# A change to a kernel

A Trainium2 kernel in raw Bass. Each change is traced through the code before it is run; then its result is given, and at the end why.

## The inputs

From the reference program:

~~~python
D_MODEL = 1024
BATCH = 1
SEQ = 1024
DEPTH = 1
HEAD_DIM = 64
N_HEADS_A = 8
N_HEADS_B = 4
N_HEADS_MEM = 4
W_A = N_HEADS_A * HEAD_DIM
W_B = N_HEADS_B * HEAD_DIM
W_M = N_HEADS_MEM * HEAD_DIM
MIX_WIDTH = W_A + W_B + W_M
DILATED_PATTERNS = ((128, 1), (512, 4), (2048, 16))
N_IDX_HEADS = 8
IDX_DIM = 64
TOPK_MAX = 256
N_MEM = 256
Q_BLOCK = 128
RMS_EPS = 1e-6
SPLIT_SIZES = (W_A, W_A, W_A, W_B, HEAD_DIM, HEAD_DIM, W_M, MIX_WIDTH,
               N_IDX_HEADS * IDX_DIM, IDX_DIM, N_IDX_HEADS)
IN_COLS = W_A * 3 + W_B + 2 * HEAD_DIM + W_M + MIX_WIDTH + N_IDX_HEADS * IDX_DIM + IDX_DIM + N_IDX_HEADS
kernel_name = "hybrid_dilated_dsa_memory_block"
_drawn_inputs = setup_inputs
def setup_inputs(seed: int = 0) -> dict:
    key = jax.random.key(seed)
    ks = jax.random.split(key, 8)
    f32 = jnp.float32
    x = jax.random.normal(ks[0], (BATCH, SEQ, D_MODEL), f32)
    mem = jax.random.normal(ks[1], (BATCH, N_MEM, D_MODEL), f32)
    g_in = 1.0 + 0.01 * jax.random.normal(ks[2], (DEPTH, D_MODEL), f32)
    g_mem = 1.0 + 0.01 * jax.random.normal(ks[3], (DEPTH, D_MODEL), f32)
    w_in = jax.random.normal(ks[4], (DEPTH, D_MODEL, IN_COLS), f32) * (D_MODEL ** -0.5)
    w_mem_kv = jax.random.normal(ks[5], (DEPTH, D_MODEL, 2 * W_M), f32) * (D_MODEL ** -0.5)
    w_out = jax.random.normal(ks[6], (DEPTH, MIX_WIDTH, D_MODEL), f32) * (MIX_WIDTH ** -0.5)
    g_final = 1.0 + 0.01 * jax.random.normal(ks[7], (D_MODEL,), f32)
    return {"x": x, "mem": mem, "g_in": g_in, "g_mem": g_mem, "w_in": w_in,
            "w_mem_kv": w_mem_kv, "w_out": w_out, "g_final": g_final}
def setup_inputs(seed=0):
    import zlib
    import numpy as np
    out = dict(_drawn_inputs(seed))
    spreads = {}
    factors = {'g_in': 4.214, 'g_mem': 8.0, 'g_final': 5.722}
    for name, (base, spread) in spreads.items():
        noise = np.random.default_rng([zlib.crc32(name.encode()), seed]).standard_normal(out[name].shape)
        drawn = base * np.exp(spread * noise) if base else spread * noise
        out[name] = __import__('jax').numpy.asarray(drawn.astype(out[name].dtype))
    for name, factor in factors.items():
        out[name] = (out[name] * factor).astype(out[name].dtype)
    return out
~~~

## The kernel

This version passes the check below. Parts that the changes do not touch are left out, as marked.

~~~python
import math
from contextlib import ExitStack
import numpy as np
import concourse.bass as bass
from concourse import mybir
F32 = mybir.dt.float32
F32R = mybir.dt.float32r
ALU = mybir.AluOpType
ACT = mybir.ActivationFunctionType
AX_X = mybir.AxisListType.X
P = 128
T = 1024
D = 1024
KD = D // P
NT = T // P
N_MEM = 256
MT = N_MEM // P
DH = 64
HALF = 512
H_A, H_B, H_M, H_I = 8, 4, 4, 8
# ... lines 21 to 33 left out
PAIRS = [("M", 0, 6), ("A", 0, 0), ("A", 1, 1), ("A", 2, 2), ("A", 3, 3), ("B", 0, 4), ("B", 1, 5), ("M", 1, 7)]
# ... lines 35 to 37 left out
def w_tiles():
    def q_tile(p):
        g, j, _ = PAIRS[p]
# ... lines 41 to 56 left out
W_TILES = w_tiles()
W_OF = {(what, p): n for n, (what, p, _) in enumerate(W_TILES)}
N_W = len(W_TILES)
PRE_W = W_OF["q", 0] + 1
# ... lines 61 to 66 left out
ENDING = {0: (("gate", NP - 2), 0), 1: (("q", NP - 1), 0), 3: (("gate", NP - 2), 1), 5: (("q", NP - 1), 1)}
LAST_GATE_AT = [(NP - 3, 4), (NP - 3, 5)]
def width(w):
    return sum(n for _, n in W_TILES[w][2])
# ... lines 71 to 84 left out
def projection_of_step(s):
    p, i = pair_of_step(s)
    if p == NP - 2:
        kind, b = ENDING.get(i, (None, None))
# ... lines 89 to 114 left out
SHARED_ROW = 3
# ... lines 116 to 168 left out
def choice_plan():
    stream = [(n, slot) for n in range(len(IDX_TILES)) for slot in range(PORTIONS)]
    portions, settled, reaches, s = {}, {}, {}, 1
    while stream:
        for place, room in enumerate(choice_room(s)):
# ... lines 174 to 176 left out
            while stream and room > 0:
# ... lines 178 to 180 left out
                assert slot <= HALVINGS or n - 1 not in settled.values() or s > max(settled)
# ... lines 182 to 188 left out
def idx_schedule(uses):
    out = []
    for j in range(PAIRS_I):
        if j + 1 < PAIRS_I:
# ... lines 193 to 200 stand in the diff
            if n >= head - 1 and (n - head + 1) % each == each - 1 and len(units) > kept:
                out.append(("unit", units.pop(0), None))
        out += [("unit", u, None) for u in units]
    return out
def build_program(nc, x, mem, g_in, g_mem, w_in, w_mem, w_out, g_final, dist_tab, a_tab, out):
    with ExitStack() as ctx:
        def sb(name, shape, dt=F32):
            return ctx.enter_context(nc.sbuf_tensor(name, shape, dt))
        def sem(name):
            return ctx.enter_context(nc.semaphore(name))
# ... lines 211 to 214 left out
        qk = sb("qk", [P, 8, T], F32R)
        kk_b = sb("kk_b", [P, 2, T], F32R)
        v_sb = sb("v_sb", [P, 2, NT, P])
        vT = sb("vT", [P, HALF])
        gate = sb("gate", [P, T])
        v_b = sb("v_b", [P, NT, DH])
        w_i = sb("w_i", [P, NT, H_I])
        bias = sb("bias", [P, 2, T])
        prob = sb("prob", [P, 2, 2, T])
        probT = sb("probT", [P, 2, 2, 4, P])
# ... lines 225 to 229 left out
        linv = sb("linv", [P, 4, 2, DH])
# ... lines 231 to 238 left out
        stat = sb("stat", [P, 5, MT + NT])
        g_rows = sb("g_rows", [2 * KD, P])
        g_cols = sb("g_cols", [P, 2 * KD])
        rungs = sb("rungs", [P, 2, HALVINGS + 1])
        km = sb("km", [P, 2, 2, N_MEM], F32R)
        v_m = sb("v_m", [P, MT, 2 * P])
        q_i = qk[:, :, :]
        kk_i = kk_b[:, :, :]
        w_raws = [w_raw[:, :, :], gate[:, :].rearrange("p (k m) -> p k m", k=KD)]
# ... lines 248 to 256 stand in the diff
                  w_raw[:, :, :].rearrange("p k m -> p (k m)")]
        y_rows = [dist[:, :], gate[:, :], bias[:, 0, :], bias[:, 1, :]] + [idx[:, T * r:T * r + T] for r in range(4)]
        gf_row = wo_raw[4]
        sq_junk = qk[:, 0, :]
        mixed = [wo_raw[r][:, 0:(NP - 2) * P].rearrange("p (q t) -> p q t", q=NP - 2) for r in MIXED_ROOM]
        def wo_chunk(split, n):
            at = HALF * (n // 4)
            return split[:, 2 * (n % 4):2 * (n % 4) + 2, at:at + HALF]
        def wo_half(split, n, b):
            at = HALF * (n // 4)
            return split[:, 2 * (n % 4) + b, at:at + HALF]
        s_ps = [ctx.enter_context(nc.psum_tensor(f"s_ps{a}", [P, T], F32)) for a in range(2)]
# ... lines 269 to 271 left out
        o_ps = ctx.enter_context(nc.psum_tensor("o_ps", [P, HALF], F32))
        j_ps = ctx.enter_context(nc.psum_tensor("j_ps", [P, HALF], F32))
        sums_bank = s_ps[1][:, HALF:T]
        turn_banks = [s_ps[0][:, 0:HALF], s_ps[0][:, HALF:T], s_ps[1][:, 0:HALF], s_ps[1][:, HALF:T],
                      pt_ps[0][:, :, :].rearrange("p a b -> p (a b)"), pt_ps[1][:, :, :].rearrange("p a b -> p (a b)")]
        x_in = [sem(f"x_in{r}") for r in range(MT + NT)]
        rows_in = sem("rows_in")
# ... lines 279 to 285 stand in the diff
        squares_ready = sem("squares_ready")
        var_ready = sem("var_ready")
        root_ready = sem("root_ready")
        x_ready = sem("x_ready")
        x_scaled = sem("x_scaled")
# ... lines 291 to 297 stand in the diff
        w_hi_ready = sem("w_hi_ready")
        w_lo_ready = sem("w_lo_ready")
        j_done = sem("j_done")
# ... lines 301 to 351 left out
        mem_t = mem.rearrange("b (t p) d -> (b t) p d", p=P)
        w_k = w_in.rearrange("l (k p) c -> (l p) k c", p=P)
        wm_k = w_mem.rearrange("l (k p) c -> (l p) k c", p=P)
# ... lines 355 to 359 left out
            return dist[:, T - P * (i + 1):T]
        def x_slice(i):
# ... lines 362 to 371 stand in the diff
        use_number = {u: m for m, u in enumerate(uses)}
        key_uses = [m for m, (kind, w, _) in enumerate(uses) if kind == "w" and W_TILES[w][0] in ("kIwI", "kvB")]
        bank_ids = []
        for m, (kind, _, _) in enumerate(uses):
            if m < n_pre:
                bank_ids.append(2 if kind == "wturn" else sum(b < 2 for b in bank_ids) % 2)
            else:
                s = steps_of_uses[m - n_pre]
                bank_ids.append(3 if key_tiles(s) <= 4 and s % 2 == 0 else 0)
        def bank_of(m):
            return [j_ps[:, :], o_ps[:, :], turn_banks[4], s_ps[0][:, HALF:T]][bank_ids[m]]
        def first_token(m):
            kind, w, b = uses[m]
            return FIRST_TOPK * P if kind == "w" and W_TILES[w][0] == "qI" and b == 0 else 0
        def out_bank(t, b):
            return s_ps[0][:, HALF:T] if (t, b) in LENT_OUT else j_ps[:, :]
        def is_split(m):
            kind, w, _ = uses[m]
            if kind == "w":
                return W_TILES[w][0] in ("kIwI", "qI", "k", "kvB", "q")
            return kind == "mem" and w < 2
# ... lines 393 to 400 left out
        def projected(w):
            return use_number[("w", w, 1)] + 1
# ... lines 403 to 406 left out
        def _(sp):
# ... lines 408 to 415 left out
                        .then_inc(w_second_in if w == 1 else w_in_sem, 16)
                    at += n
# ... lines 418 to 443 stand in the diff
                while next_w < min(w, N_W):
                    load_w(next_w)
                    next_w += 1
            def store_mixed(p, g):
                cut = slice(HALF * g, HALF * g + HALF)
                sp.wait_ge(og_ready, 2 * p + g + 1)
                sp.wait_ge(linv_used, evened(p, g))
                sp.dma_start(mixed_dram[p][:, cut], gates(p)[:, cut]).then_inc(og_stored[g], 16)
# ... lines 452 to 532 left out
        def _(pool):
# ... lines 534 to 556 left out
            def part_lo(s):
# ... lines 558 to 560 left out
                pool.tensor_tensor(qk[:, PART_SLOT[p] + 1, tokens], gates(p)[:, tokens],
                                   qk[:, PART_SLOT[p], tokens].bitcast(F32), ALU.subtract).then_inc(part_lo_ready, 1)
            pool.wait_ge(x_ready, NT // 2 - 1)
# ... lines 564 to 569 left out
            for s in range(STEPS):
# ... lines 571 to 580 left out
                if s in SETTLED_AT:
# ... lines 582 to 584 left out
                    pool.tensor_scalar(x_slice(t), picked[:, P * (t + 1) - 1::-1], -2e38, BIG,
                                       ALU.is_le, ALU.mult).then_inc(half_mask, 1)
# ... lines 587 to 600 left out
            part_lo(STEPS)
            pool.wait_ge(ysq_ready, SHARED_ROW + 1)
# ... lines 603 to 609 stand in the diff
                if squares[0]:
                    act.wait_ge(squares_ready, squares[0])
                squares[0] += 1
                act.activation(junk, x_raw[r], ACT.Square, accum_out=stat[:, 0, r:r + 1]).then_inc(squares_ready, 1)
            roots = [0]
            def root(a, b):
                act.wait_ge(var_ready, roots[0] + 1)
                roots[0] += 1
                act.activation(stat[:, 2, a:b], stat[:, 1, a:b], ACT.Sqrt).then_inc(root_ready, 1)
            def split_hi(w):
                if w == 1:
                    act.wait_ge(w_second_in, 16)
                else:
                    act.wait_ge(w_in_sem, 16 * sum(len(W_TILES[q][2]) for q in range(w + 1) if q != 1))
                if w >= 2:
                    act.wait_ge(j_done, projected(w - 2))
                n = width(w)
                act.activation(w_hl[:, w % 2, 0, :, 0:n], raw_of(w)[:, :, 0:n], ACT.Copy).then_inc(w_hi_ready, 1)
            def copy_keys(m):
                b = uses[m][2]
                cut = slice(HALF * b, HALF * b + HALF)
                act.wait_ge(j_free, m + 1)
                act.activation(kk_b[DH:P, 0, cut], kk_b[0:DH, 0, cut].bitcast(F32), ACT.Copy).then_inc(k_copied, 1)
            def evacuate(m):
                kind, w, b = uses[m]
                bank = bank_of(m)
                act.wait_ge(j_done, m + 1)
                cut = slice(HALF * b, HALF * b + HALF)
# ... lines 638 to 645 left out
                else:
                    what, p, _ = W_TILES[w]
                    if what in ("v", "kvB") and b == 1:
                        act.wait_ge(v_turned, v_turns_before(p, 1))
                    if what in ("kIwI", "kvB"):
# ... lines 651 to 653 left out
                        last = act.activation(dst, bank[DH:DH + n, :], ACT.Copy)
                    elif what == "qI":
                        at = first_token(m)
                        cut = slice(HALF * b + at, HALF * b + HALF)
                        act.activation(q_i[0:DH, 2 * p, cut], bank[0:DH, at:], ACT.Copy, scale=DH ** -0.5)
                        last = act.activation(q_i[DH:P, 2 * p + 1, cut], bank[DH:P, at:], ACT.Copy, scale=DH ** -0.5)
                    elif what == "k":
                        last = act.activation(qk[:, K_SLOT[p % 2], cut], bank[:, :], ACT.Copy)
                    elif what == "v":
                        last = act.activation(vT[:, :], bank[:, :], ACT.Copy)
                    elif what == "q" and PAIRS[p][0] != "B":
                        last = act.activation(qk[:, Q_SLOT[p], cut], bank[:, :], ACT.Copy, scale=query_scale(p, 0))
                    elif what == "q":
                        for a in range(2):
                            rows = slice(DH * a, DH * a + DH)
                            last = act.activation(qk[rows, Q_SLOT[p], cut], bank[rows, :], ACT.Copy,
                                                  scale=query_scale(p, a))
                    else:
                        if p == NP - 1:
                            act.wait_ge(pv_done, CHUNK0[(NP - 3) * NT])
                        elif p >= 1:
# ... lines 675 to 681 stand in the diff
                    act.activation(gates(W_TILES[w][1]), gates(W_TILES[w][1]), ACT.Silu).then_inc(gate_ready, 1)
            def high(v):
                half, k = v // KD, v % KD
                act.wait_ge(turned, v + 1)
# ... lines 686 to 731 stand in the diff
                    act.wait_ge(idx_scored, n + 1)
                    if n >= 4:
                        act.wait_ge(idx_added, n - 3)
                    keys = P * (i + 1)
                    act.activation(relu[n % 4][:, 0:keys], idx_ps[n % 3][:, 0:keys], ACT.Relu).then_inc(relu_ready, 1)
                elif k == KD - 1:
# ... lines 738 to 750 stand in the diff
                    act.wait_ge(out_done, 2 * (n - 1))
                act.activation(w_hl[:, n % 2, 0, 0:NP - 2, :], mixed[n % 2], ACT.Copy).then_inc(mix_hi_ready, 1)
            def part_hi(s):
                p, g = PART_AT[s]
                tokens = slice(HALF * g, HALF * g + HALF)
                act.wait_ge(og_ready, 2 * p + g + 1)
                act.wait_ge(linv_used, evened(p, g))
                act.activation(qk[:, PART_SLOT[p], tokens], gates(p)[:, tokens], ACT.Copy).then_inc(part_hi_ready, 1)
            def square_row(t):
# ... lines 760 to 765 left out
                act.activation(sq_junk, y_rows[t], ACT.Square, accum_out=stat[:, 0, t:t + 1]).then_inc(ysq_ready, 1)
            def y_root(n, a, b):
                act.wait_ge(yvar_ready, n + 1)
                act.activation(stat[:, 2, a:b], stat[:, 1, a:b], ACT.Sqrt).then_inc(yroot_ready, 1)
            next_w = PRE_W + 2
            def copy_probT(s, c):
# ... lines 772 to 776 left out
                act.activation(probT[:, g % 2, 0, 0:n, :], pt_ps[0][:, 0:n, :], ACT.Copy).then_inc(pt_ready[0], 1)
            def keep_values(p, b):
# ... lines 779 to 781 left out
                act.activation(dst, pt_ps[0][:, :, 0:n], ACT.Copy).then_inc(v_kept, 1)
# ... lines 783 to 789 left out
            for s in range(STEPS + 1):
# ... lines 791 to 801 left out
                if s < STEPS:
# ... lines 803 to 810 left out
                    for n in wo_of_step(s):
                        act.wait_ge(wo_in[WO_ROOM[n]], 16 * (len(rooms_before(n)) + 1))
                        act.wait_ge(j_done, use_number["w", N_W - 1, n // 4] + 1)
                        act.activation(wo_chunk(wo_hi, n), wo_raw[WO_ROOM[n]].rearrange("p (b c) -> p b c", b=2),
                                       ACT.Copy).then_inc(wo_hi_ready, 1)
# ... lines 816 to 819 left out
                if s in MIX_AT and s <= STEPS - NT:
                    act.wait_ge(j_done, projected(N_W - 1))
# ... lines 822 to 835 left out
            act.activation(y_rows[SHARED_ROW], y_rows[SHARED_ROW], ACT.Copy,
                           scale=stat[:, 3, SHARED_ROW:SHARED_ROW + 1]).then_inc(y_scaled, 1)
            y_root(2, LAST_ROWS[0], NT)
        @block.vector
        def _(dve):
# ... lines 841 to 845 left out
            def variance(a, b, ready):
                dve.tensor_scalar(stat[:, 1, a:b], stat[:, 0, a:b], 1.0 / D, EPS, ALU.mult, ALU.add).then_inc(ready, 1)
            def inverse_root(a, b):
                v, r, y, t = (stat[:, n, a:b] for n in range(1, 5))
                link(dve.reciprocal(y, r))
                link(dve.scalar_tensor_tensor(out=t, in0=y, scalar=-0.5, in1=y, op0=ALU.mult, op1=ALU.mult))
                link(dve.scalar_tensor_tensor(out=t, in0=t, scalar=1.0, in1=v, op0=ALU.mult, op1=ALU.mult))
                link(dve.scalar_tensor_tensor(out=y, in0=t, scalar=1.5, in1=y, op0=ALU.add, op1=ALU.mult))
            def low(v):
                half, k = v // KD, v % KD
                dve.wait_ge(hi_ready, v + 1)
                at = (slice(None), k, slice(HALF * half, HALF * half + HALF))
# ... lines 858 to 864 stand in the diff
                link(dve.tensor_tensor_reduce(junk, x_raw[r][:, 0:HALF], x_raw[r][:, 0:HALF], 1.0, 0.0,
                                              ALU.mult, ALU.add, partial))
                link(dve.tensor_tensor_reduce(junk, x_raw[r][:, HALF:D], x_raw[r][:, HALF:D], 1.0, 0.0,
                                              ALU.mult, ALU.add, stat[:, 0, r:r + 1]))
                link(dve.scalar_tensor_tensor(out=stat[:, 0, r:r + 1], in0=stat[:, 0, r:r + 1], scalar=1.0, in1=partial,
                                              op0=ALU.mult, op1=ALU.add))
            chains = [0]
            def begin_chain(a, b, squared):
                dve.wait_ge(squares_ready, squared)
                variance(a, b, var_ready)
            def end_chain(a, b):
                chains[0] += 1
                dve.wait_ge(root_ready, chains[0] + 1)
                inverse_root(a, b)
# ... lines 879 to 904 stand in the diff
                if kind == "mem":
                    dve.wait_ge(j_free, m + 1)
                    dve.scalar_tensor_tensor(out=km[:, w, 1, :], in0=bank[:, 0:N_MEM], scalar=1.0,
                                             in1=km[:, w, 0, :].bitcast(F32), op0=ALU.mult,
                                             op1=ALU.subtract).then_inc(j_split, 1)
                    return
                what, p, _ = W_TILES[w]
                at = first_token(m)
                cut = slice(HALF * b + at, HALF * b + HALF)
                dve.wait_ge(j_free, m + 1)
                def part(dst, rows, hi, scale=1.0):
                    return dve.scalar_tensor_tensor(out=dst, in0=bank[rows, at:], scalar=scale, in1=hi.bitcast(F32),
                                                    op0=ALU.mult, op1=ALU.subtract)
                lower, upper, both = slice(0, DH), slice(DH, P), slice(0, P)
                if what in ("kIwI", "kvB"):
                    part(kk_b[lower, 1, cut], lower, kk_b[lower, 0, cut])
                    last = part(kk_b[upper, 1, cut], lower, kk_b[lower, 0, cut])
                elif what == "k":
                    slot = K_SLOT[p % 2]
                    last = part(qk[both, slot + 1, cut], both, qk[both, slot, cut])
                elif what == "qI":
                    part(q_i[upper, 2 * p, cut], lower, q_i[lower, 2 * p, cut], DH ** -0.5)
                    last = part(q_i[lower, 2 * p + 1, cut], upper, q_i[upper, 2 * p + 1, cut], DH ** -0.5)
                elif PAIRS[p][0] != "B":
                    hi, lo = qk[:, Q_SLOT[p], cut], qk[:, Q_SLOT[p] + 1, cut]
                    last = part(lo, both, hi, query_scale(p, 0))
                else:
                    hi, lo = qk[:, Q_SLOT[p], cut], qk[:, Q_SLOT[p] + 1, cut]
# ... lines 933 to 945 stand in the diff
            dve.wait_ge(j_free, use_number[("wturn", 0, 0)] + 1)
            for what, u, k in idx_schedule(uses):
                if what == "fill":
                    if k == KD - 1 and is_split(u):
                        split_low(u)
# ... lines 951 to 955 left out
                if h == 0:
                    dve.tensor_scalar(x_slice(i), relu[u % 4][:, 0:n], wt, None, ALU.mult).then_inc(idx_added, 1)
                else:
# ... lines 959 to 966 stand in the diff
                xs, n = x_slice(t), P * (t + 1)
                level, step, count, extra, flag, late = (tk[:, c:c + 1] for c in (0, 1, 2, 3, 5, 4))
                some = picked[:, 0:n]
                if slot == 0:
                    dve.wait_ge(idx_masked, t - FIRST_TOPK + 1)
                    link(dve.tensor_scalar(rungs[:, 1, :], rungs[:, 0, :], reach[:, t - FIRST_TOPK:t - FIRST_TOPK + 1],
                                           None, ALU.mult))
                    link(dve.memset(level, 0.0))
                elif slot <= HALVINGS:
                    link(dve.tensor_scalar(unread[:, 0:n], xs, level, None, ALU.is_ge, ALU.add, accum_out=count))
                    link(dve.tensor_scalar(step, count, float(TOPK), rungs[:, 1, slot - 1:slot], ALU.is_ge, ALU.mult))
                    link(dve.tensor_scalar(level, level, rungs[:, 1, slot:slot + 1], step, ALU.subtract, ALU.add))
                elif slot == HALVINGS + 1:
                    if t > FIRST_TOPK:
                        dve.wait_ge(mask_ready, t - FIRST_TOPK)
                    link(dve.tensor_scalar(level, rungs[:, 1, HALVINGS:], -1.01, level, ALU.mult, ALU.add))
                    link(dve.tensor_scalar(some, xs[:, ::-1], level, None, ALU.is_lt, ALU.add, accum_out=count))
                    link(dve.tensor_scalar(extra, count, -1.0, float(n - TOPK), ALU.mult, ALU.add))
                elif slot == HALVINGS + 2:
                    link(dve.scalar_tensor_tensor(out=some, in0=some, scalar=NEVER, in1=xs[:, ::-1],
                                                  op0=ALU.mult, op1=ALU.subtract))
# ... lines 988 to 1015 left out
            def add_bias(s, a):
# ... lines 1017 to 1028 left out
                if g == "A":
                    if i == 0:
                        dve.wait_ge(bias_in, 32 * p)
                    table, scale = bias[:, a, T - n:T], 1.0
                else:
# ... lines 1034 to 1037 left out
                    table, scale = dist_of(i), slope_of(p, a)
                dve.tensor_tensor_reduce(dst, s_ps[a][:, 0:n], table, scale, 3e38, ALU.add, ALU.min,
                                         low_out).then_inc(biased[a], 1)
            def copy_probT(s, c):
# ... lines 1042 to 1046 left out
                dve.tensor_copy(probT[:, g % 2, 1, 0:n, :], pt_ps[1][:, 0:n, :]).then_inc(pt_ready[1], 1)
            def invert_sums(p, g):
# ... lines 1049 to 1054 left out
                dve.tensor_copy(linv[:, :, :, :], inverse.unsqueeze(3).broadcast_to([P, 4, 2, DH])).then_inc(linv_ready, 1)
            def await_gate(p):
                dve.wait_ge(gate_ready, sum(w <= W_OF["gate", p] for (what, _), w in W_OF.items() if what == "gate"))
            def even_out(p, g):
                cut = slice(HALF * g, HALF * g + HALF)
                dve.wait_ge(linv_turned, evened(p, g))
                dve.tensor_tensor(gates(p)[:, cut], sums_bank, gates(p)[:, cut], ALU.mult).then_inc(linv_used, 1)
            def take_values(p, g):
                cut = slice(HALF * g, HALF * g + HALF)
                dve.wait_ge(pv_done, CHUNK0[p * NT + 4 * g + 4])
                dve.tensor_tensor(gates(p)[:, cut], o_ps[:, :], gates(p)[:, cut], ALU.mult).then_inc(og_ready, 1)
# ... lines 1066 to 1081 left out
            def final_norm(t):
                dve.scalar_tensor_tensor(out=y_rows[t], in0=y_rows[t], scalar=stat[:, 3, t:t + 1], in1=gf_row,
                                         op0=ALU.mult, op1=ALU.mult).then_inc(y_final, 1)
# ... lines 1085 to 1151 left out
        def _(pe):
            pe.wait_ge(ident_ready, 2)
            def turn(v):
                half, k = v // KD, v % KD
                pe.wait_ge(x_ready, (NT // 2 - 1) * (half + 1))
                pe.wait_ge(x_scaled, half + 1)
                if v >= 6:
                    pe.wait_ge(lo_ready, v - 5)
                for c in range(4):
                    last = pe.transpose(turn_banks[v % 6][:, P * c:P * c + P], x_raw[4 * half + c][:, P * k:P * k + P],
                                        ident[:, :])
# ... lines 1163 to 1170 stand in the diff
                        k = 2 * n + a
                        last = pe.transpose(turn_banks[n][:, at:at + P], x_raw[NT + t][:, P * k:P * k + P], ident[:, :])
                last.then_inc(mem_turned, 1)
            def fill(m, ks=range(KD)):
                kind, w, b = uses[m]
                bank = bank_of(m)
                if free_before(m) > 0 and ks[0] == 0:
# ... lines 1178 to 1187 stand in the diff
                    for t in range(MT):
                        for f in range(2):
                            at = N_MEM * t + P * f
                            last = pe.transpose(bank[:, at:at + P], vmT[:, f, P * t:P * t + P], ident[:, :])
                elif kind == "wturn":
                    pe.wait_ge(j_free, use_number["w", 0, 1] + 1)
                    for t in range(NT):
                        last = pe.transpose(bank[:, H_I * t:H_I * t + H_I],
                                            w_iT[t // 4][:, P * (t % 4):P * (t % 4) + P], ident[0:H_I, 0:H_I])
                else:
                    if ks[0] == 0:
                        pe.wait_ge(w_lo_ready, w + 1)
                    n = width(w)
                    hi, lo = w_hl[:, w % 2, 0], w_hl[:, w % 2, 1]
# ... lines 1202 to 1208 stand in the diff
                                             start=(k == 0 and q == 0), stop=(k == KD - 1 and q == 2))
                if kind not in ("w", "mem") or ks[-1] == KD - 1:
                    last.then_inc(j_done, 1)
            def stay_busy(turns):
                for n in range(turns):
                    pe.transpose(j_ps[:, P * (n % 4):P * (n % 4) + P], ident[:, :], ident[:, :])
            pe.wait_ge(rows_in, 32)
            pe.transpose(o_ps[:, 0:2 * KD], g_rows[:, :], ident[0:2 * KD, 0:2 * KD]).then_inc(g_turned, 1)
            def turn_rows(half, rows):
                on_dve = 3 * half
                for n, r in enumerate(rows):
                    if r in (2, 7):
                        pe.wait_ge(x_scaled, half + 1)
                    else:
                        on_dve += 1
                        pe.wait_ge(x_ready, on_dve)
                    c = P * (r % 4)
                    for v in range(6):
                        bank = turn_banks[(KD * half + v) % 6]
# ... lines 1228 to 1254 stand in the diff
                last = [None, None]
                for c in range(0, n, HALF):
                    keys = slice(c, min(c + HALF, n))
                    for m, (q, k) in enumerate([(q_hi, keys_hi), (q_lo, keys_hi), (q_hi, keys_lo)]):
                        for a in range(2):
                            rows = slice(DH * a, DH * a + DH)
# ... lines 1261 to 1263 left out
            def score_unit(u):
                i, h = IDX_UNITS[u]
                if h % 2 == 0 and i == FIRST_TOPK:
# ... lines 1267 to 1273 stand in the diff
                    pe.wait_ge(relu_ready, u - 2)
                tile = slice(P * i, P * i + P)
                for c in range(0, P * (i + 1), HALF):
                    keys = slice(c, min(c + HALF, P * (i + 1)))
# ... lines 1278 to 1281 left out
            for what, n, k in idx_schedule(uses):
                if what == "fill":
# ... lines 1284 to 1294 stand in the diff
                if i % 4 == 0:
                    wait_evacuated(pe, use_number["w", W_OF["q", p], i // 4])
                    if ("kvB", p) in W_OF:
                        pe.wait_ge(k_copied, key_uses.index(use_number["w", W_OF["kvB", p], i // 4]) + 1)
                if s >= 1 and key_tiles(s) > 4 >= key_tiles(s - 1):
                    lent = [m for m, b in enumerate(bank_ids) if b == 3 and steps_of_uses[m - n_pre] < s]
# ... lines 1301 to 1310 left out
                elif g == "A":
                    hi, lo = (qk[:, K_SLOT[p % 2] + n, :] for n in range(2))
# ... lines 1313 to 1328 left out
            def values(s, c):
# ... lines 1330 to 1336 left out
                if s == 0:
                    wait_evacuated(pe, n_pre - 1)
# ... lines 1339 to 1353 left out
            def turn_values(s):
                p, b = v_turn_of_step(s)
                pe.wait_ge(j_free, use_number["w", *projection_of_step(s - 1)] + 1)
# ... lines 1357 to 1373 left out
            def project_out(t, b):
                n = OUT_TILES.index(t)
                bank = out_bank(t, b)
# ... lines 1377 to 1383 left out
                else:
                    wait_evacuated(pe, len(uses) - 1)
# ... lines 1386 to 1455 left out
def window_tables():
    d, _ = distance_table()
# ... lines 1458 to 1482 left out
~~~

## The check

Each version is built for the chip and then run in the instruction-level simulator with its race detector on. The run must end, and the outputs must be finite and agree with the reference within bounds. A version can fail by a data race, a semaphore race, a deadlock, NaN or inf, wrong values, a read of memory that it has not written, or a refusal by the build. The simulator fills memory that was never written with NaN and refuses most reads of bytes that still belong to an earlier tile. The race detector takes semaphore waits and drains, with what follows from them, as order. Queue order serves between TensorE's matmuls and transposes, except in the row-tile case below; on another engine it does not order a compute instruction's write after an earlier compute instruction's read, whatever the distance. It also counts as data races, when nothing orders them, two engines on one PSUM bank and 32-partition quadrant, reads included; two matmuls from different row tiles of one tiling mode into one bank and quadrant; and two Pool instructions in which different Q7 cores both read or both write the same 16 partitions, the cores being counted from each operand's start partition. A wait on an engine's compute instruction covers its earlier compute instructions. Most reads of SBUF or PSUM bytes last written under another tensor's name are refused, padding included.

## Change 1, to the kernel above

~~~diff
--- before.py
+++ after.py
@@ -193,8 +193,8 @@
             mine = [m for m, (kind, w, _) in enumerate(uses) if kind == "w" and w == W_OF["qI", j + 1]]
             head, each, kept = 4, 1, HELD_UNITS
         else:
-            mine = [m for m, (kind, _, _) in enumerate(uses) if kind == "mem"]
-            head, each, kept = 8, 2, 0
+            mine = [m for m, (kind, w, _) in enumerate(uses) if kind == "w" and w == W_OF["q", 0]]
+            head, each, kept = 4, 1, 0
         units = list(range(PER_PAIR * j, PER_PAIR * (j + 1)))
         for n, (m, k) in enumerate([(m, k) for m in mine for k in range(KD)]):
             out.append(("fill", m, k))
@@ -248,9 +248,11 @@
         x_raw = [idx[:, 0:T], idx[:, T:2 * T], idx[:, 2 * T:3 * T], idx[:, 3 * T:4 * T], picked[:, :], dist[:, :],
                  bias[:, 0, :], bias[:, 1, :], prob[:, 1, 0, :], prob[:, 1, 1, :]]
         memT = v_sb[:, :, :, :].rearrange("p a b c -> p (a b c)").rearrange("p (k m) -> p k m", k=KD)
-        wm_raw = probT[:, :, :, :, :].rearrange("p a b c d -> p (a b c d)").rearrange("p (a k m) -> p a k m", a=2, k=KD)
+        wm_first = probT[:, :, :, :, :].rearrange("p a b c d -> p (a b c d)").rearrange("p (a k m) -> p a k m", a=2, k=KD)
+        wm_raw = [wm_first[:, w] for w in range(2)]
+        wm_raw += [prob[:, 0, w, :].rearrange("p (k m) -> p k m", k=KD) for w in range(2)]
         relu = [prob[:, 0, 0, :], prob[:, 0, 1, :], prob[:, 1, 0, :], prob[:, 1, 1, :]]
-        w_iT = [vT[0:H_I, :], v_b[0:H_I, :, :].rearrange("p t f -> p (t f)")]
+        w_iT = [linv[0:H_I, :, :, :].rearrange("p c a f -> p (c a f)"), v_b[0:H_I, :, :].rearrange("p t f -> p (t f)")]
         vmT = vT[:, 0:2 * N_MEM].rearrange("p (a m) -> p a m", a=2)
         wo_hi, wo_lo = h_hi, h_lo
         wo_raw = [bias[:, 0, :], bias[:, 1, :], v_sb[:, 1, :, :].rearrange("p t f -> p (t f)"), picked[:, :],
@@ -279,7 +281,8 @@
         g_turned = sem("g_turned")
         g_ready = sem("g_ready")
         mem_turned = sem("mem_turned")
-        mem_ready = sem("mem_ready")
+        mem_scaled = sem("mem_scaled")
+        mem_kept = [sem("mem_kept_act"), sem("mem_kept_dve")]
         consts_in = sem("consts_in")
         ident_ready = sem("ident_ready")
         eight_ready = sem("eight_ready")
@@ -291,7 +294,7 @@
         turned = sem("turned")
         hi_ready = sem("hi_ready")
         lo_ready = sem("lo_ready")
-        wm_in = [sem("wm_in0"), sem("wm_in1")]
+        wm_in = [sem(f"wm_in{w}") for w in range(4)]
         w_in_sem = sem("w_in_sem")
         w_second_in = sem("w_second_in")
         x_inverse = sem("x_inverse")
@@ -362,10 +365,10 @@
             return idx[:, X_OFF[i]:X_OFF[i] + P * (i + 1)]
         def dist_of(i):
             return dist_slice(i) if i < FIRST_TOPK else x_slice(i)
-        uses = [("w", w, b) for b in range(2) for w in range(2)] + [("wturn", 0, 0)]
+        uses = [("mem", w, 0) for w in range(4)]
+        uses += [("w", 0, 0), ("w", 1, 0), ("memturn", 0, 0), ("w", 0, 1), ("w", 1, 1), ("wturn", 0, 0)]
         uses += [("w", W_OF["qI", j], b) for j in range(1, PAIRS_I) for b in range(2)]
-        uses += [("mem", w, 0) for w in range(4)]
-        uses += [("w", W_OF["q", 0], 0), ("memturn", 0, 0), ("w", W_OF["q", 0], 1)]
+        uses += [("w", W_OF["q", 0], b) for b in range(2)]
         n_pre = len(uses)
         steps_of_uses = [s for s in range(STEPS) if projection_of_step(s)]
         uses += [("w", *projection_of_step(s)) for s in steps_of_uses]
@@ -418,26 +421,28 @@
             def load_rows(r):
                 sp.dma_start(x_raw[r], x_t[r] if r < NT else mem_t[r - NT]).then_inc(x_in[r], 16)
             def load_wm(w):
-                if w >= 2:
-                    sp.wait_ge(j_done, use_number["mem", w - 2, 0] + 1)
-                sp.dma_start(wm_raw[:, w % 2], wm_k[:, :, P * w:P * w + P]).then_inc(wm_in[w % 2], 16)
+                sp.dma_start(wm_raw[w], wm_k[:, :, P * w:P * w + P]).then_inc(wm_in[w], 16)
             sp.dma_start(g_rows[0:KD, :], g_in.rearrange("l (k p) -> (l k) p", p=P)).then_inc(rows_in, 16)
             sp.dma_start(g_rows[KD:2 * KD, :], g_mem.rearrange("l (k p) -> (l k) p", p=P)).then_inc(rows_in, 16)
+            for r in range(NT, NT + MT):
+                load_rows(r)
+            load_wm(0)
             for r in range(NT // 2):
                 load_rows(r)
+            load_wm(1)
+            load_wm(2)
             load_w(0)
             load_w(1)
-            for r in range(NT // 2, NT + MT):
-                load_rows(r)
+            load_rows(4)
+            load_rows(5)
+            load_wm(3)
+            load_rows(6)
+            load_rows(7)
             load_w(2)
-            load_wm(0)
-            load_wm(1)
             sp.wait_ge(turned, 2 * KD)
             sp.dma_start(dist[:, :], dist_tab).then_inc(consts_in, 16)
             for w in range(3, PRE_W + 1):
                 load_w(w)
-            load_wm(2)
-            load_wm(3)
             next_w = PRE_W + 1
             def load_ahead(w):
                 nonlocal next_w
@@ -603,7 +608,7 @@
             pool.tensor_tensor(y_rows[SHARED_ROW], y_rows[SHARED_ROW], gf_row, ALU.mult).then_inc(y_gained, 1)
         @block.scalar
         def _(act):
-            junk = prob[:, 0, 0, :]
+            junk = qk[:, 4, :]
             squares = [0]
             def square_sum(r):
                 act.wait_ge(x_in[r], 16)
@@ -675,7 +680,7 @@
                             act.wait_ge(og_stored[b], 16 * p)
                         last = act.activation(gates(p)[:, cut], bank[:, :], ACT.Copy)
                 last.then_inc(j_free, 1)
-                if m in key_uses and m > 0:
+                if m in key_uses and m != use_number["w", 0, 0]:
                     copy_keys(m)
                 if kind == "w" and W_TILES[w][0] == "gate" and b == 1:
                     act.wait_ge(j_free, m + 1)
@@ -686,46 +691,53 @@
                 act.activation(h_hi[:, k, HALF * half:HALF * half + HALF], turn_banks[v % 6], ACT.Copy,
                                scale=g_cols[:, k:k + 1]).then_inc(hi_ready, 1)
             def keep_mem(k):
+                act.wait_ge(g_ready, 1)
                 act.wait_ge(mem_turned, k // 2 + 1)
                 cut = slice(N_MEM * (k % 2), N_MEM * (k % 2) + N_MEM)
                 act.activation(memT[:, k, :], turn_banks[k // 2][:, cut], ACT.Copy,
-                               scale=g_cols[:, KD + k:KD + k + 1]).then_inc(mem_ready, 1)
+                               scale=g_cols[:, KD + k:KD + k + 1]).then_inc(mem_kept[0], 1)
             act.wait_ge(eight_ready, 1 + HALVINGS + 1)
             act.activation(stat[:, 2, 0:1], rungs[:, 0, 0:1], ACT.Sqrt).then_inc(root_ready, 1)
             def scale_row(r, chain):
                 act.wait_ge(x_inverse, chain)
                 act.activation(x_raw[r], x_raw[r], ACT.Copy, scale=stat[:, 3, r:r + 1]).then_inc(x_scaled, 1)
+            first = use_number["w", 0, 0]
+            square_sum(NT)
+            root(NT, NT + MT)
+            act.wait_ge(x_inverse, 1)
+            act.activation(x_raw[NT + 1], x_raw[NT + 1], ACT.Copy, scale=stat[:, 3, NT + 1:NT + 2]).then_inc(mem_scaled, 1)
+            keep_mem(0)
+            keep_mem(2)
             square_sum(0)
+            keep_mem(4)
+            keep_mem(6)
             square_sum(2)
-            root(0, 3)
-            square_sum(3)
+            evacuate(0)
+            root(0, 4)
+            scale_row(2, 2)
             split_hi(0)
-            root(3, 4)
-            scale_row(2, 1)
+            evacuate(1)
             split_hi(1)
-            act.wait_ge(g_ready, 1)
             for v in range(KD):
                 high(v)
+            evacuate(2)
             square_sum(4)
             square_sum(5)
             square_sum(6)
             root(4, 8)
-            evacuate(0)
+            evacuate(3)
             scale_row(7, 3)
-            copy_keys(0)
+            evacuate(first)
+            copy_keys(first)
             for v in range(KD, 2 * KD):
                 high(v)
-            evacuate(1)
-            square_sum(NT)
-            square_sum(NT + 1)
-            root(NT, NT + MT)
-            evacuate(2)
+            evacuate(first + 1)
+            evacuate(first + 2)
+            evacuate(first + 3)
             split_hi(2)
-            evacuate(3)
-            for k in range(KD):
-                keep_mem(k)
+            evacuate(first + 4)
             split_hi(3)
-            evacuate(4)
+            evacuate(first + 5)
             for what, n, k in idx_schedule(uses):
                 if what == "unit":
                     i, _ = IDX_UNITS[n]
@@ -738,13 +750,7 @@
                     evacuate(n)
                     if uses[n][0] == "w" and uses[n][2] == 1:
                         split_hi(uses[n][1] + 2)
-            m = use_number["w", W_OF["q", 0], 0]
-            evacuate(m)
-            evacuate(m + 1)
-            evacuate(m + 2)
-            split_hi(PRE_W + 1)
-            m += 3
-            assert m == n_pre
+            m = n_pre
             def mix_hi(n):
                 act.wait_ge(mixed_in[n % 2], 16 * (n // 2 + 1))
                 if n >= 2:
@@ -858,7 +864,7 @@
                 dve.scalar_tensor_tensor(out=h_lo[at], in0=turn_banks[v % 6], scalar=g_cols[:, k:k + 1],
                                          in1=h_hi[at].bitcast(F32), op0=ALU.mult,
                                          op1=ALU.subtract).then_inc(lo_ready, 1)
-            junk = prob[:, 0, 1, 0:HALF]
+            junk = linv[:, :, :, :].rearrange("p c a f -> p (c a f)")
             def square_sum(r):
                 dve.wait_ge(x_in[r], 16)
                 partial = stat[:, 4, r:r + 1]
@@ -879,26 +885,11 @@
                 dve.drain().then_inc(x_inverse, 1)
             def scale_row(r):
                 dve.tensor_scalar(x_raw[r], x_raw[r], stat[:, 3, r:r + 1], None, ALU.mult).then_inc(x_ready, 1)
-            def scale_rows(a, b, squared):
-                begin_chain(a, b, squared)
-                end_chain(a, b)
-                for r in range(a, b if a >= NT else b - 1):
-                    scale_row(r)
-            dve.wait_ge(g_turned, 1)
-            dve.tensor_copy(g_cols[:, :], o_ps[:, 0:2 * KD]).then_inc(g_ready, 1)
-            square_sum(1)
-            dve.wait_ge(g_ready, 1)
-            begin_chain(0, 3, 2)
-            end_chain(0, 3)
-            scale_row(0)
-            begin_chain(3, 4, 3)
-            scale_row(1)
-            end_chain(3, 4)
-            scale_row(3)
-            for v in range(KD):
-                low(v)
-            square_sum(7)
-            scale_rows(4, 8, 6)
+            def keep_mem(k):
+                dve.wait_ge(mem_turned, k // 2 + 1)
+                cut = slice(N_MEM * (k % 2), N_MEM * (k % 2) + N_MEM)
+                dve.tensor_scalar(memT[:, k, :], turn_banks[k // 2][:, cut], g_cols[:, KD + k:KD + k + 1], None,
+                                  ALU.mult).then_inc(mem_kept[1], 1)
             def split_low(m):
                 kind, w, b = uses[m]
                 bank = bank_of(m)
@@ -933,13 +924,36 @@
                     part(lo[lower, :], lower, hi[lower, :], query_scale(p, 0))
                     last = part(lo[upper, :], upper, hi[upper, :], query_scale(p, 1))
                 last.then_inc(j_split, 1)
+            dve.wait_ge(g_turned, 1)
+            dve.tensor_copy(g_cols[:, :], o_ps[:, 0:2 * KD]).then_inc(g_ready, 1)
+            square_sum(NT + 1)
+            dve.wait_ge(g_ready, 1)
+            begin_chain(NT, NT + MT, 1)
+            end_chain(NT, NT + MT)
+            dve.tensor_scalar(x_raw[NT], x_raw[NT], stat[:, 3, NT:NT + 1], None, ALU.mult).then_inc(mem_scaled, 1)
+            square_sum(1)
+            for k in (1, 3, 5, 7):
+                keep_mem(k)
+            square_sum(3)
+            begin_chain(0, 4, 3)
+            end_chain(0, 4)
+            for r in (0, 1, 3):
+                scale_row(r)
             split_low(0)
+            split_low(1)
+            for v in range(KD):
+                low(v)
+            square_sum(7)
+            begin_chain(4, 8, 6)
+            end_chain(4, 8)
+            for r in (4, 5, 6):
+                scale_row(r)
+            split_low(use_number["w", 0, 0])
             for v in range(KD, 2 * KD):
                 low(v)
-            split_low(1)
-            scale_rows(NT, NT + MT, 8)
-            split_low(2)
-            split_low(3)
+            split_low(use_number["w", 1, 0])
+            split_low(use_number["w", 0, 1])
+            split_low(use_number["w", 1, 1])
             def largest(i):
                 dve.tensor_reduce(reach[:, i - FIRST_TOPK:i - FIRST_TOPK + 1], x_slice(i), AX_X, ALU.max,
                                   apply_absolute_value=True).then_inc(reach_ready, 1)
@@ -959,8 +973,6 @@
                     dve.wait_ge(idx_added, u - len(IDX_TILES) + 1)
                     dve.scalar_tensor_tensor(out=x_slice(i), in0=relu[u % 4][:, 0:n], scalar=wt, in1=x_slice(i),
                                              op0=ALU.mult, op1=ALU.add).then_inc(idx_added, 1)
-            for b in range(2):
-                split_low(use_number["w", W_OF["q", 0], b])
             dve.wait_ge(idx_added, len(IDX_UNITS))
             largest(IDX_TILES[0])
             def choose(t, slot):
@@ -1163,8 +1175,7 @@
                 last.then_inc(turned, 1)
             def turn_mem(n):
                 if n == 0:
-                    pe.wait_ge(x_ready, NT - 2 + MT)
-                    pe.wait_ge(lo_ready, 2 * KD)
+                    pe.wait_ge(mem_scaled, MT)
                 for a in range(2):
                     for t in range(MT):
                         at = N_MEM * a + P * t
@@ -1178,10 +1189,10 @@
                     wait_evacuated(pe, free_before(m) - 1)
                 if kind == "mem":
                     if ks[0] == 0:
-                        pe.wait_ge(wm_in[w % 2], 16 * (w // 2 + 1))
-                        pe.wait_ge(mem_ready, KD)
+                        pe.wait_ge(wm_in[w], 16)
                     for k in ks:
-                        last = pe.matmul(bank[:, 0:N_MEM], wm_raw[:, w % 2, k, :], memT[:, k, :],
+                        pe.wait_ge(mem_kept[k % 2], k // 2 + 1)
+                        last = pe.matmul(bank[:, 0:N_MEM], wm_raw[w][:, k, :], memT[:, k, :],
                                          start=(k == 0), stop=(k == KD - 1))
                 elif kind == "memturn":
                     pe.wait_ge(j_free, use_number["mem", 3, 0] + 1)
@@ -1202,7 +1213,7 @@
                     passes = [(hi, h_hi), (hi, h_lo), (lo, h_hi)]
                     at = first_token(m)
                     for k in ks:
-                        if m < 4:
+                        if w < 2:
                             pe.wait_ge(lo_ready, KD * b + k + 1)
                         for q, (a, c) in enumerate(passes):
                             last = pe.matmul(bank[0:n, at:], a[:, k, 0:n], c[:, k, HALF * b + at:HALF * b + HALF],
@@ -1228,27 +1239,31 @@
                         last = pe.transpose(bank[:, c:c + P], x_raw[r][:, P * v:P * v + P], ident[:, :])
                         if n == 3:
                             last.then_inc(turned, 1)
+            first = use_number["w", 0, 0]
             pe.wait_ge(squares_ready, 1)
-            stay_busy(10)
-            pe.wait_ge(squares_ready, 2)
-            stay_busy(10)
-            turn_rows(0, [0, 1, 2, 3])
+            stay_busy(18)
+            for n in range(KD // 2):
+                turn_mem(n)
             pe.wait_ge(g_ready, 1)
-            fill(0, range(0, 2))
+            fill(0)
+            fill(1)
+            for a in range(2):
+                pe.wait_ge(mem_kept[a], KD // 2)
+            turn_rows(0, [0, 1, 3, 2])
+            fill(2)
             turn(6)
             turn(7)
-            fill(0, range(2, KD))
-            fill(1)
+            fill(3)
+            fill(first)
             pe.wait_ge(lo_ready, KD)
             turn_rows(1, [4, 5, 7, 6])
-            fill(2, range(0, 2))
+            fill(first + 1)
             turn(KD + 6)
             turn(KD + 7)
-            fill(2, range(2, KD))
-            fill(3)
-            for n in range(KD // 2):
-                turn_mem(n)
-            fill(4)
+            fill(first + 2)
+            fill(first + 3)
+            fill(first + 4)
+            fill(first + 5)
             def product(banks, q, keys_hi, keys_lo, i, n):
                 q_hi, q_lo = qk[:, q, :], qk[:, q + 1, :]
                 tile = slice(P * i, P * i + P)
@@ -1267,7 +1282,8 @@
                     wait_evacuated(pe, use_number["w", W_OF["qI", h // 2], 1])
                     if u == 0:
                         pe.wait_ge(k_copied, 2)
-                        pe.wait_ge(mem_ready, KD)
+                        for a in range(2):
+                            pe.wait_ge(mem_kept[a], KD // 2)
                 if u == 2:
                     wait_evacuated(pe, use_number["wturn", 0, 0])
                 if u >= 3:
@@ -1284,11 +1300,7 @@
                     fill(n, range(k, k + 1))
                 else:
                     score_unit(n)
-            m = use_number["w", W_OF["q", 0], 0]
-            for _ in range(3):
-                fill(m)
-                m += 1
-            assert m == n_pre
+            m = n_pre
             def scores(s):
                 p, i = pair_of_step(s)
                 g = PAIRS[p][0]
~~~

### Trace

1. The hunks, in order.
- `idx_schedule`: the last pair is interleaved with the two `q` 0 uses (head 4, each 1) in place of the `mem` uses.
- `wm_raw` becomes four rooms, two in `probT` and two in `prob[:, 0, w, :]`; `w_iT[0]` moves from `vT` to `linv`.
- `mem_ready` is replaced by `mem_scaled` and `mem_kept[0..1]`; `wm_in` grows to four semaphores.
- `uses`: `mem` 0..3 are m = 0..3, then (w0,b0)=4, (w1,b0)=5, `memturn`=6, (w0,b1)=7, (w1,b1)=8, `wturn`=9.
- SP: `load_wm` loses its `j_done` wait; rows 8 and 9 load first.
- ACT: `junk` moves to `qk[:, 4, :]`; the `copy_keys` test changes; `keep_mem` handles k = 0, 2, 4, 6; the prologue is reordered; three tail evacuations and `split_hi(PRE_W + 1)` go.
- DVE: `junk` moves to `linv`; a new `keep_mem` handles k = 1, 3, 5, 7 out of `turn_banks`; the prologue is reordered; two tail `split_low` calls go.
- PE: `turn_mem` waits on `mem_scaled`; `fill` of `mem` waits per k; `m < 4` becomes `w < 2`; the prologue is reordered; three tail fills go.

2. Do the square and root counts agree? ACT increments `squares_ready` for rows 8, 0, 2, 4, 5, 6, giving 1..6. DVE waits 1 in `begin_chain(NT, NT + MT, 1)` (row 8; row 9 is its own), 3 in `begin_chain(0, 4, 3)` (rows 0, 2; rows 1, 3 its own) and 6 in `begin_chain(4, 8, 6)` (row 7 its own). `root_ready` has one warm-up increment plus three roots, and `end_chain` waits 2, 3, 4. `x_inverse` reaches 1, 2, 3; ACT waits 1 for row 9, 2 in `scale_row(2, 2)`, 3 in `scale_row(7, 3)`. Each number matches its chain.

3. Is `mem_scaled` ambiguous with two incrementing engines? ACT adds 1 after scaling `x_raw[9]`, DVE adds 1 after scaling `x_raw[8]`. The only printed wait is `pe.wait_ge(mem_scaled, MT)` with MT = 2, the full total, so only both increments together meet it. ACT's in-place write of `x_raw[9]` follows DVE's reads of that row through `dve.drain().then_inc(x_inverse, 1)`; DVE's write of `x_raw[8]` follows ACT's square through `squares_ready >= 1`.

4. What does `turn_mem(n)` write? For a in 0..1 and t in 0..1, `at = 256a + 128t` and `k = 2n + a`, into `turn_banks[n][:, at:at + P]`. So chunk k = 2n lies in columns 0:256 and k = 2n + 1 in columns 256:512 of the same view. `s_ps[a]` is `[P, T]` fp32, 4096 bytes a partition; each `turn_banks` entry is 512 fp32 = 2048 bytes. The Trainium skill, page "PSUM — Partial Sum Buffer", gives a bank as 2 KiB per partition, so `turn_banks[n]` is one bank across all four quadrants. `mem_turned` reaches n + 1 once, after the four transposes.

5. Who reads these banks? Both `keep_mem` functions use `turn_banks[k // 2][:, cut]` with `cut` starting at `N_MEM * (k % 2)`.
- n = 0: ACT k = 0 reads `s_ps[0][:, 0:256]`, DVE k = 1 reads `s_ps[0][:, 256:512]`; both wait `mem_turned >= 1`.
- n = 1: ACT k = 2 and DVE k = 3 on `s_ps[0][:, 512:1024]`, both at `mem_turned >= 2`.
- n = 2: k = 4 and k = 5 on `s_ps[1][:, 0:512]`, at 3.
- n = 3: k = 6 and k = 7 on `s_ps[1][:, 512:1024]`, at 4.
All reads span partitions 0 to 127. Before the change ACT alone read all eight chunks; each bank now has two reading engines.

6. Does any wait order ACT's `keep_mem(0)` against DVE's `keep_mem(1)`? ACT before DVE would need DVE to wait on something that follows ACT's read. DVE's printed waits up to that point are `g_turned`, `x_in[9]`, `g_ready`, `squares_ready >= 1`, `root_ready >= 2`, `x_in[1]` and `mem_turned >= 1`. The two ACT increments among them come from `square_sum(NT)` and `root(NT, NT + MT)`, both earlier than `keep_mem(0)`. `mem_turned` comes from PE, whose waits so far are `ident_ready`, `rows_in`, `squares_ready >= 1` and `mem_scaled >= 2`, all earlier as well. DVE never waits on `mem_kept[0]`.
The other direction: ACT's waits are `x_inverse >= 1`, `g_ready >= 1` and `mem_turned >= 1`, whose DVE sources all precede `keep_mem(1)`. ACT never waits on `mem_kept[1]`. DVE's next wait on ACT, `squares_ready >= 3`, stands after all four of its `keep_mem` calls. The `link` helper is left out, but neither `keep_mem` calls it.

7. Do the disjoint columns help? The same PSUM page states that a ScalarE read paired with a VectorE read on one bank and quadrant raised the collision error in every run measured, whether the bytes were the same or disjoint columns of the bank. The check counts two engines on one bank and quadrant as a data race, reads included. The pair in step 6 is exactly that, and the argument repeats for banks 1 to 3, since no cross wait lies between those calls either. This is a data race fixed by the semaphore graph, whatever the timing.

8. Does a hang come earlier? PE needs `squares_ready >= 1` (row 8 loaded first) and `mem_scaled >= 2`, both met by steps 2 and 3 without PE work other than `g_turned`. `stay_busy(18)` writes `j_ps` only. Both readers are therefore reached. Further on, `turn(6)` needs `lo_ready >= 1`; DVE's `low(0)` stands behind `split_low(1)`, which needs `j_free >= 2`, and ACT's `evacuate(1)` precedes `high(0)`, so that chain advances. `free_before` and `wait_evacuated` are left out.

9. The projection banks. `bank_ids` for m = 0..9 is 0, 1, 0, 1, 0, 1, 0, 1, 0, 2. `fill(1)` writes `o_ps`, which DVE read for `g_cols`; `pe.wait_ge(g_ready, 1)` precedes it. `fill(0)` at k waits `mem_kept[k % 2] >= k // 2 + 1`: k = 0 needs ACT's first, k = 3 DVE's second, k = 7 DVE's fourth, which names the writer of each `memT[:, k, :]`. `turn_rows(0, ...)` overwrites the turn banks after both `mem_kept` reach 4.

10. The moved rooms. `wm_raw[2..3]` are written by their own DMAs under the name `prob` and read after `wm_in[w] >= 16`, one DMA per semaphore. Both junk targets left `prob[:, 0]`, which removes that clash. `relu[0]` overwrites `wm_raw[2]` only after `idx_scored >= 1`, later on PE than `fill(3)`. DVE's `junk` is 4·2·64 = 512 fp32, equal to HALF. `w_iT[0]` shares `linv` with it: `evacuate(first)` writes it after `scale_row(7, 3)` waited `x_inverse >= 3`, the drain that follows `square_sum(7)`. ACT's `junk` is now float32r; the Trainium skill does not say whether an activation with an accumulator output has a limit on that dtype.

11. The removed tail. The `q` 0 uses are now filled, evacuated and split inside the schedule: `split_hi(uses[n][1] + 2)` at b = 1 gives `W_OF["q", 0] + 2 = PRE_W + 1`, the removed call, and `is_split` holds for `q`. The unit count per pair depends on lines left out; leftover units are appended by the last line of the loop.

12. Weighing. The counts in steps 2, 3, 9 and 11 close, and no cycle appears in the printed waits. One fault is certain on every schedule and sits in the prologue: ACT's `keep_mem(0)` and DVE's `keep_mem(1)` read the first bank of `s_ps[0]` with no order between them. The forecast is that the race detector reports this PSUM bank conflict first.

Verdict before the run: it fails with a data race (chance of passing: 4 in 100).

### Result

The version failed with a data race.

~~~text
PsumBankConflict: PSUM bank conflict (core 0): DVE READ(s_ps0) and the earlier Activation READ(s_ps0) both use PSUM bank 0, partitions 0-31, and nothing orders them: the earlier instruction is Activation instruction #5 and engine DVE is only synchronized with Activation instructions through #4.
Prior Instruction I-486 : ACT Activation wait:S[mem_turned]>=1 out=[dt.float32@v_sb_set:[[2048, 128], [1, 256]]] in=[dt.float32@s_ps0_set:[[1024, 128], [1, 256]], 0, dt.float32@g_cols_set+8:[[16, 128], [1, 1]], 0] func=ActivationFunctionType.Copy  update:S[mem_kept_act]++1
Current Instruction I-1633 : DVE TensorScalarPtr wait:S[mem_turned]>=1 out=[dt.float32@v_sb_set+256:[[2048, 128], [1, 256]]] in=[dt.float32@s_ps0_set+256:[[1024, 128], [1, 256]], dt.float32@g_cols_set+9:[[16, 128], [1, 1]]] op0=AluOpType.mult reverse0=False op1=AluOpType.bypass reverse1=False apply_transpose=False is_tensor_scalar_addr=False is_scalar_tensor_tensor=False is_tensor_tensor_scan=False negate_second_output=False  update:S[mem_kept_dve]++1
~~~

## Trying a fix

Step 6 of the trace found this. Activation instruction I-486 is `keep_mem(0)`; DVE instruction I-1633, at `s_ps0` offset 256, is `keep_mem(1)`. Both wait only for `mem_turned` at 1 on bank 0. Each bank needs a single reader or an order between the two engines; here whole banks, not alternate chunks, should alternate between engines.

~~~diff
--- before.py
+++ after.py
@@ -708,8 +708,8 @@
             act.activation(x_raw[NT + 1], x_raw[NT + 1], ACT.Copy, scale=stat[:, 3, NT + 1:NT + 2]).then_inc(mem_scaled, 1)
             keep_mem(0)
-            keep_mem(2)
+            keep_mem(1)
             square_sum(0)
             keep_mem(4)
-            keep_mem(6)
+            keep_mem(5)
             square_sum(2)
             evacuate(0)
@@ -933,5 +933,5 @@
             dve.tensor_scalar(x_raw[NT], x_raw[NT], stat[:, 3, NT:NT + 1], None, ALU.mult).then_inc(mem_scaled, 1)
             square_sum(1)
-            for k in (1, 3, 5, 7):
+            for k in (2, 3, 6, 7):
                 keep_mem(k)
             square_sum(3)
@@ -1192,5 +1192,5 @@
                         pe.wait_ge(wm_in[w], 16)
                     for k in ks:
-                        pe.wait_ge(mem_kept[k % 2], k // 2 + 1)
+                        pe.wait_ge(mem_kept[k // 2 % 2], 2 * (k // 4) + k % 2 + 1)
                         last = pe.matmul(bank[:, 0:N_MEM], wm_raw[w][:, k, :], memT[:, k, :],
                                          start=(k == 0), stop=(k == KD - 1))
~~~

ACT now reads turn banks 0 and 2, DVE banks 1 and 3. The waits in `fill` become 1, 2 on ACT, 1, 2 on DVE, then 3, 4 on each, and both totals stay `KD // 2`, which the later waits use. No new cross wait can close a cycle. The main risk is a second fault hidden behind the first: the slot that `q` 0 takes among the index queries, or the moved rooms, rest partly on left-out lines. Chance of passing: 72 in 100.

The patched version passed the check.

The run confirms the patched version under the check; it was not run on a chip. The patch cures the fault: each turn bank in this evacuation has one reading engine, and no order between the engines is added. Given up is reading both chunks of one bank at once; the split between engines stays. The cause's "Both wait only for `mem_turned` at 1" misses ACT's `act.wait_ge(g_ready, 1)`.

## Why change 1 failed

The rule that decides is in the check: two engines on one PSUM bank and 32-partition quadrant need an order between them, reads included, and disjoint columns are no exception. The Trainium skill, page "PSUM — Partial Sum Buffer", agrees. In the earlier kernel ACT alone read these chunks.

On a chip an overlap raises `PSUM_COLLISION` and the readers mostly get wrong data (this version not run there).

The trace in hindsight. The forecast was right, and steps 5 to 7 decided it. Step 6's list of ACT's waits is incomplete: it leaves out `eight_ready`, `x_in[8]` and the `var_ready >= 1` of `root(NT, NT + MT)`, whose DVE source in `begin_chain` also precedes `keep_mem(1)`. Step 8 left `free_before` and `wait_evacuated` unseen, step 6 the `link` helper, step 11 the unit count per pair. The failing run was built and reached the simulator, so the doubt of step 10 about the float32r `junk` with an accumulator output is settled for the build; the patched version keeps it and the schedule of step 11, which settles those for the check only.

To carry over. When the evacuation of PSUM is divided between ScalarE and VectorE, map each index to its 2 KiB bank and quadrants, and check that each bank and quadrant has one reading engine or an order between the two. Disjoint columns of one bank do not separate them.
